# A change to a kernel

A Trainium2 kernel in raw Bass. Each change is traced through the code before it is run; then its result is given, and at the end why.

## The inputs

From the reference program:

~~~python
D_MODEL = 1024
BATCH = 1
SEQ = 256
DEPTH = 1
CHUNK = 64
HEAD_DIM = 64
N_HEADS_A = 8
N_HEADS_B = 8
D_A = N_HEADS_A * HEAD_DIM
D_B = N_HEADS_B * HEAD_DIM
D_MIX = D_A + D_B
N_LEFT_CHUNKS = 8
BAND_CHUNKS = N_LEFT_CHUNKS + 1
REL_CLIP = 128
Q_BLOCK = 128
D_FF = 2816
CONV_WIDTH = 3
LN_EPS = 1e-5
DEEPNORM_ALPHA = (2.0 * DEPTH) ** 0.25
DEEPNORM_BETA = (8.0 * DEPTH) ** -0.25
PROJ_COLS = 3 * D_A + N_HEADS_A + 3 * D_B
SPLITS = (D_A, 2 * D_A, 3 * D_A, 3 * D_A + N_HEADS_A,
          3 * D_A + N_HEADS_A + D_B, 3 * D_A + N_HEADS_A + 2 * D_B)
DEPTH_2 = 2
RET_HEADS = 4
RET_DK = 256
RET_DV = 512
RET_CHUNK = 128
MLA_HEADS = 8
MLA_NOPE = 128
MLA_ROPE = 64
MLA_V = 128
MLA_Q_RANK = 256
MLA_KV_RANK = 256
ATTN_Q_BLOCK = 128
MOBA_HEADS = 16
MOBA_DH = D_MODEL // MOBA_HEADS
MOBA_BLOCK = 256
MOBA_TOPK = 3
MOBA_Q_CHUNK = 32
ROPE_THETA = 10000.0
RMS_EPS = 1e-6
NEG = -1e30
DN_ALPHA = (2.0 * DEPTH_2) ** 0.25
DN_BETA = (8.0 * DEPTH_2) ** -0.25
N_ODD = DEPTH_2 // 2
def setup_inputs(seed=0):
    out = dict(first_inputs(seed))
    for name, value in second_inputs(seed + 1).items():
        if name != "x":
            out[name + "_2"] = value
    return out
def setup_inputs(seed=0):
    import zlib
    import numpy as np
    out = dict(_drawn_inputs(seed))
    spreads = {}
    factors = {'rel_bias': 3.554,
     'conv_b': 6.068,
     'ln2_b': 2.72,
     'q_norm_even_2': 8.0,
     'w_uq_even_2': 2.99,
     'kv_norm_even_2': 8.0}
    for name, (base, spread) in spreads.items():
        noise = np.random.default_rng([zlib.crc32(name.encode()), seed]).standard_normal(out[name].shape)
        drawn = base * np.exp(spread * noise) if base else spread * noise
        out[name] = __import__('jax').numpy.asarray(drawn.astype(out[name].dtype))
    for name, factor in factors.items():
        out[name] = (out[name] * factor).astype(out[name].dtype)
    return out
~~~

## The kernel

This version passes the check below. Parts that the changes do not touch are left out, as marked.

~~~python
from contextlib import ExitStack
import numpy as np
import concourse.bass as bass
from concourse import mybir
ALU = mybir.AluOpType
ACT = mybir.ActivationFunctionType
AX_X = mybir.AxisListType.X
F32 = mybir.dt.float32
F32R = mybir.dt.float32r
I32 = mybir.dt.int32
P = 128
S = 256
NT = S // P
D = 1024
# ... lines 15 to 23 left out
NEG = -1e30
# ... lines 25 to 28 left out
HD = 64
SCALE_64 = HD ** -0.5
# ... lines 31 to 36 left out
C2 = float(np.float32(0.0019350051879882812))
C3 = TWO_PI - C1 - C2
QA, KA, VA, FA, QB, KB, VB = 0, 512, 1024, 1536, 1544, 2056, 2568
RQ, RK, RV, RG, MQ, MKV, MKR, MG = 0, 1024, 2048, 4096, 6144, 6400, 6656, 6720
def chunks():
# ... lines 42 to 47 left out
    def feat(name, c0, s, half):
        add(f"{name}{half}", "F", 2, "X", k8, "act", ("copy_feat", name[0], s, half),
            ("w_in", None, cols(c0 + 256 * half, 256)))
    add("f", "F", 1, "X", k8, "dve", ("forget",), ("w_in", None, None))
    feat("kA", KA, 0, 0)
    feat("qA", QA, 0, 0)
    add("vA", "A", 4, "X", k8, "act", ("copy_tok", 0), ("w_in", None, cols(VA, 512)))
# ... lines 55 to 57 left out
    add("vB", "A", 4, "X", k8, "act", ("copy_tok", 1), ("w_in", None, cols(VB, 512)))
# ... lines 59 to 70 left out
    def mla(half):
        for a in (0, 1):
            add(f"mg{half}{a}", "F", 2, "X", k8, "dve", ("gate", 0, a),
                ("w_in_even", None, cols(MG + 512 * half + 256 * a, 256)), after_job=16 + 4 * half, at=2 + a)
# ... lines 75 to 131 left out
    at, held, n_act, n_dve, u = 0, [None] * 4, 0, 0, 0
    for c, ch in enumerate(out):
# ... lines 134 to 136 left out
        else:
            at = ch.get("at", (at + w - 1) // w * w % 4)
            ch["bank"], ch["before"] = at, {b: held[b] for b in range(at, at + w) if held[b] is not None}
            for b in range(at, at + w):
                held[b] = c
            at = (at + w) % 4
# ... lines 143 to 150 left out
CH = chunks()
BY = {ch["name"]: i for i, ch in enumerate(CH)}
PIECES = [(c, i) for c, ch in enumerate(CH) for i in range(ch["n"])]
NU = len(PIECES)
OVER = {}
for _first, _tiles, _before in (([("up01", 0), ("up01", 1), ("up01", 2), ("up01", 3)], (8, 12, 16, 20), None),
                                ([("rv0", _i) for _i in range(4)], (0, 4, 8, 12), "down"),
                                ([("mv0", _i) for _i in range(4)], (0, 4, 8, 12), "out2")):
    for (_c, _i), _t in zip(_first, _tiles):
        OVER[CH[BY[_c]]["u0"] + _i] = (_t, None if _before is None else CH[BY[_before]]["u0"] + 16)
RINGED = [u for u in range(NU) if u not in OVER]
RING_AT = {u: i for i, u in enumerate(RINGED)}
def slot_free(u):
    if u in OVER:
        return OVER[u][1]
    return RINGED[RING_AT[u] - RING] + 1 if RING_AT[u] >= RING else None
def piece_size(u):
    c, i = PIECES[u]
    return 512 if CH[c]["kind"] == "C" or (CH[c]["kind"], i) == ("Q1", 1) else PIECE
JOBS = []
for h in range(8):
    JOBS.append(dict(kind="fox", s=0, h=h, qk=["f", f"kA{h // 4}", f"qA{h // 4}"], v="vA", g=None, tile=h // 2))
for h in range(8):
    JOBS.append(dict(kind="band", s=1, h=h, qk=[f"kB{h // 4}", f"qB{h // 4}"], v="vB", g=None, tile=4 + h // 2))
for h in range(8):
    JOBS.append(dict(kind="mla", s=0, h=h % 4, qk=["kpe", f"mlaq{h // 4}", f"mlakv{h // 4}"], v=f"mlakv{h // 4}",
                     g=f"mg{h // 4}{h // 2 % 2}", tile=h))
# ... lines 178 to 185 stand in the diff
    return len(TJ) - 1
def plan():
    order, given, pending, turning = [], set(), [], []
    state = dict(hi=0, lo=0, credit=0)
    def emit(step, *gives):
        order.append(step)
        given.update(gives)
    def background():
        if pending and pending[0][0] <= given:
            _, steps, gives = pending.pop(0)
            for st in steps:
                emit(st)
            given.update(gives)
    def require(names):
        while not names <= given:
            if not pending[0][0] <= given:
# ... lines 202 to 319 left out
    emit(("bias",))
# ... lines 321 to 325 left out
    rest = norm_second(0, CH[BY["up01"]]["u0"] + 3)
    run("up01", 0, early=4, between=rest)
    first = [("turn", new_t(("up", t), ("conv", t), False, t, t, 2)) for t in (0, 1)]
    first = [first[0], ("conv", 0), first[1], ("conv", 1), ("gelu", 0)]
    for j in range(2, FT + 2):
        if j < FT:
            run(f"up{j}", 0, tail=first if j == 2 else ())
# ... lines 333 to 340 left out
    rest = norm_second(1, CH[BY["rv0"]]["u0"] + 4)
    run("rv0", 0, early=4, between=rest)
# ... lines 343 to 373 left out
    rest = norm_second(2, CH[BY["mv0"]]["u0"] + 4)
    run("mv0", 0, early=4, between=rest)
# ... lines 376 to 409 left out
for _s in ORDER:
    if _s[0] == "turn":
        d = TJ[_s[1]]["dst"]
        if d[0] == "S":
            for _i in range(TJ[_s[1]]["tiles"]):
                _seen[("S", d[1] + _i)] = ("turn", _s[1])
        elif d[0] == "X":
            _seen[d] = ("turn", _s[1])
        else:
            assert d[0] == "conv"
    elif _s[0] == "ylo":
        for _j in (_s[1], _s[1] + 1):
            _seen[("S", JOBS[_j]["tile"])] = ("y", _s[1] // 2)
    elif _s[0] == "mm":
        FILLED[_s] = dict(_seen)
MN_TURN = [_s[1] for _s in ORDER if _s[0] == "turn" and TJ[_s[1]]["src"][0] == "mn"]
# ... lines 426 to 432 stand in the diff
NCONST = _at
def constants():
    c = np.zeros((P, NCONST), np.float32)
    def put(name, a):
        c[:, CONST[name][0]:CONST[name][1]] = a
    q, k = np.arange(P)[:, None], np.arange(P)[None, :]
    tri = np.where(k <= q, 0.0, NEG).astype(np.float32)
# ... lines 440 to 450 stand in the diff
    put("freq", np.stack([1.0 / f64[p % 64 // 32 * 16 + p % 16], 1.0 / f256], 1).astype(np.float32))
    put("sign", np.where(p % 32 < 16, -1.0, 1.0)[:, None])
    return c
def decay_table():
    g = 1.0 - 2.0 ** (-5.0 - np.arange(4, dtype=np.float64))
    d = np.arange(S)[None, :] - np.arange(P)[:, None]
    t = np.where(d[None] >= 0, g[:, None, None] ** np.maximum(d, 0)[None], 0.0) / 16.0
    return np.ascontiguousarray(t.transpose(1, 0, 2)).astype(np.float32)
def build(nc, t):
    with ExitStack() as ctx:
        def sb(name, shape, dt=F32):
            return ctx.enter_context(nc.sbuf_tensor(name, shape, dt))
        def sem(name):
            return ctx.enter_context(nc.semaphore(name))
        raw = sb("raw", [P, RAW, PIECE])
# ... lines 466 to 471 left out
        res = sb("res", [P, NT, D])
        decay = sb("decay", [P, 4, S])
        ryb = sb("ryb", [P, NT, 512])
        cst = sb("cst", [P, NCONST])
        qT = [sb(f"qT{s}", [P, 4, S]) for s in (0, 1)]
        kT = [sb(f"kT{s}", [P, 4, S]) for s in (0, 1)]
        vv = [sb(f"v{s}", [P, NT, 512]) for s in (0, 1)]
        gate = sb("gate", [P, 2, NT, 512])
        qpeT = sb("qpeT", [P, 2, S])
        kpeT = sb("kpeT", [P, 1, S])
        rot = sb("rot", [P, NT, 512])
        rtmp = sb("rtmp", [P, NT, 512])
        pr = sb("pr", [P, 2, 3 * P])
        ptb = sb("ptb", [P, 2, 3 * P])
        yb = sb("yb", [P, 512])
# ... lines 487 to 494 stand in the diff
        bias = gate[:, :, :, :].rearrange("p s t n -> p (s t n)").rearrange("p (h k) -> p h k", h=8)
        conv = [vv[b][:, 0, :].rearrange("p (i s) -> p i s", i=2) for b in (0, 1)]
        gel = [vv[b][:, 1, 0:256] for b in (0, 1)]
        hh = [vv[b][:, 1, 256:512] for b in (0, 1)]
        gateT = gate[:, :, :, :].rearrange("p s t n -> p s (t n)").rearrange("p s (f q) -> p s f q", f=4)
        gb = gate[:, :, :, :].rearrange("p s t n -> p s (t n)")
        rgain = pr[:, :, :].rearrange("p b n -> p (b n)")[:, 0:512]
        ang = qT[0][:, 0:2, :]
        turns = qT[0][:, 2:4, :]
        wrap = qT[1][:, 0:2, :]
        sin_arg = kT[0][:, 0:2, :]
        cos_arg = kT[0][:, 2:4, :]
        posi = ptb[:, 0, 0:S].bitcast(I32)
        posf = ptb[:, 1, 0:S]
        latent = rot
# ... lines 510 to 519 left out
        def const(name):
            a, b = CONST[name]
            return cst[:, a:b]
        ident = const("ident")
        def home(u, parts):
            ring, over = ((w_hi, S_hi), (w_lo, S_lo))[parts == "lo"]
            if u in OVER:
                at = OVER[u][0]
                return over[:, at:at + 4, :].rearrange("p k s -> p (k s)")
            return ring[:, RING_AT[u] % RING, :]
        landed = [sem(f"landed{i}") for i in range(RAW)]
        hi_done, lo_done, w_used = sem("hi_done"), sem("lo_done"), sem("w_used")
        evac_act, evac_dve = sem("evac_act"), sem("evac_dve")
        t_ready, t_hi, t_lo = sem("t_ready"), sem("t_hi"), sem("t_lo")
        sc_ready, max_done, exp_done = sem("sc_ready"), sem("max_done"), sem("exp_done")
        pt_ready, pt_copied, o_ready, y_done = sem("pt_ready"), sem("pt_copied"), sem("o_ready"), sem("y_done")
        p_done, y_hi, y_lo = sem("p_done"), sem("y_hi"), sem("y_lo")
# ... lines 537 to 542 stand in the diff
        ang_done, sin_done, tab_done = sem("ang_done"), sem("sin_done"), sem("tab_done")
        z_ready, ln_ready = sem("z_ready"), sem("ln_ready")
        tap_act, tap_dve, gelu_done, h_done, h_hi, h_lo = (sem("tap_act"), sem("tap_dve"), sem("gelu_done"),
                                                           sem("h_done"), sem("h_hi"), sem("h_lo"))
        conv_done = sem("conv_done")
        pow_done, x_ready = sem("pow_done"), sem("x_ready")
        pow_in = sem("pow_in")
        mn_ready = sem("mn_ready")
        sq_done = sem("sq_done")
        half_ready = sem("half_ready")
        tile_done = sem("tile_done")
        th_done = sem("th_done")
        rope_done = sem("rope_done")
        rs_ready, rp_done, ro_ready, ry_done = sem("rs_ready"), sem("rp_done"), sem("ro_ready"), sem("ry_done")
        stored = sem("stored")
        qn_copied, kn_copied, raw_copied = sem("qn_copied"), sem("kn_copied"), sem("raw_copied")
        dve_chain, act_chain, pool_chain = sem("dve_chain"), sem("act_chain"), sem("pool_chain")
# ... lines 560 to 572 left out
        def chunk_waits(eng, c, banks):
            waits = {}
            for b in banks:
# ... lines 576 to 587 left out
                else:
                    who = evac_act if old["who"] == "act" else evac_dve
# ... lines 590 to 592 left out
        def wait_chunk_evac(eng, name):
            ch = CH[BY[name]]
            eng.wait_ge(evac_act if ch["who"] == "act" else evac_dve, ch["count"])
# ... lines 596 to 602 left out
        def bank_free(eng, step):
            for before in BANK_BEFORE[step]:
# ... lines 605 to 609 left out
                elif kind == "scores":
                    eng.wait_ge(max_done, n + 2)
# ... lines 612 to 628 left out
        def _(sp):
# ... lines 630 to 634 left out
            for step in ORDER:
                if step == ("load", "start"):
                    sp.dma_start(ident, t["const"][:, 0:P]).then_inc(ident_in, 16)
                    for tt, q in ((0, 0), (1, 0), (0, 1), (1, 1)):
                        sp.dma_start(res[:, tt, q * 512:(q + 1) * 512],
# ... lines 640 to 643 left out
                elif step[0] == "split_lo":
                    if len(step) == 2 and step[1] + RAW < NU:
                        load_piece(step[1] + RAW)
                    if step[1] == CH[BY["down"]]["u0"] - 24:
                        sp.wait_ge(y_lo, 8)
                        sp.dma_start(posi, t["positions_2"].partition_broadcast(P)).then_inc(pos_in, 16)
                    if step == ("split_lo", 0):
                        sp.dma_start(cst[:, P:], t["const"][:, P:]).then_inc(const_in, 16)
                        sp.dma_start(bforget, t["b_forget"]).then_inc(bf_in, 16)
                    elif step[1] == 4:
                        sp.dma_start(bias[:, :, :], t["bias"]).then_inc(bias_in, 16)
# ... lines 655 to 657 left out
                elif step == ("store",):
                    for i in range(2 * NT):
                        tt, q = divmod(i, 2)
                        sp.wait_ge(x_ready, 2 * NT * 3 + i + 1)
                        sp.dma_start(t["out"][0, tt * P:(tt + 1) * P, q * 512:(q + 1) * 512],
                                     res[:, tt, q * 512:(q + 1) * 512]).then_inc(stored, 16)
            sp.wait_ge(stored, 16 * 2 * NT)
        @block.tensor
        def _(pe):
# ... lines 667 to 681 left out
            def mm(step):
# ... lines 683 to 687 left out
                kind, b0, tiles = ch["kind"], ch["bank"], ch["tiles"]
# ... lines 689 to 704 left out
                if kind == "F":
                    wait_operand(step, ch, [("X", tt, part) for tt in range(NT)])
                    for k in range(4 * part, 4 * part + 4):
                        w = slice(k * P, (k + 1) * P)
                        last = three(acc[:, b0, i * S:(i + 1) * S], wh[:, w], wl[:, w], hi[:, k, :], lo[:, k, :],
                                     k == 0, k == KT - 1)
                elif ch.get("by_token"):
                    tt = part
                    wait_operand(step, ch, [("X", tt, 2 * i // 4)])
                    for e in range(2):
                        x = 2 * i + e
                        w = slice(e * 512, (e + 1) * 512)
                        last = three(acc[:, b0 + tt, :], hi[:, x, tt * P:(tt + 1) * P], lo[:, x, tt * P:(tt + 1) * P],
                                     wh[:, w], wl[:, w], x == 0, x == len(tiles) - 1)
                elif kind == "A":
# ... lines 720 to 722 left out
                    w = slice(part * 512, (part + 1) * 512)
# ... lines 724 to 726 left out
                elif kind in ("B", "C"):
# ... lines 728 to 730 left out
                    for nn in range(2) if whole else [step[3]]:
                        w = slice(nn * n, (nn + 1) * n)
# ... lines 733 to 740 left out
                elif i == 0:
                    wait_operand(step, ch, [("S", k) for k in tiles])
                    for f in (2 * part, 2 * part + 1):
                        for x, k in enumerate(tiles):
                            w = slice(x * 512 + f * P, x * 512 + f * P + P)
                            last = three(acc[:, b0 + f // 2, (f % 2) * S:(f % 2 + 1) * S], wh[:, w], wl[:, w],
                                         hi[:, k, :], lo[:, k, :], x == 0, x == 1)
                elif kind == "Q1":
                    for x, k in enumerate(tiles):
                        w = slice(x * 256 + part * P, x * 256 + part * P + P)
                        last = three(acc[:, b0 + 2, part * S:(part + 1) * S], wh[:, w], wl[:, w], hi[:, k, :], lo[:, k, :],
                                     x == 0, x == 1)
                else:
                    for x, k in enumerate(tiles):
                        w = slice(x * 512, x * 512 + 512)
                        last = three(acc[:, b0 + 2 + part, :], hi[:, k, part * P:(part + 1) * P],
                                     lo[:, k, part * P:(part + 1) * P], wh[:, w], wl[:, w], x == 0, x == 1)
                if part == 1 and (whole or step[3] == 1):
                    last.then_inc(w_used, 1)
            def scores(step):
                j = step[1]
                pair = (j, j + 1)
                s, kind = JOBS[j]["s"], JOBS[j]["kind"]
                for name in JOBS[j]["qk"] + JOBS[j + 1]["qk"]:
                    if BY[name] in ROPES:
# ... lines 766 to 773 stand in the diff
                    last = {}
                    for i in pair:
                        h, dst = JOBS[i]["h"], job[:, i % 2, c0:c0 + nk]
                        rows = slice(64 * (h % 2), 64 * (h % 2) + 64)
                        if kind == "mla":
# ... lines 779 to 793 stand in the diff
            def pt(step):
                j = step[1]
                pe.wait_ge(p_done, j + 1)
                bank_free(pe, step)
                for b in range(3):
                    last = nc.tensor.transpose(job[:, 2 + j % 2, b * P:(b + 1) * P], pr[:, j % 2, b * P:(b + 1) * P], ident)
                last.then_inc(pt_ready, 1)
            def pv(step):
                j = step[1]
                jb = JOBS[j]
                s, h = jb["s"], jb["h"]
                wait_chunk_evac(pe, jb["v"])
                pe.wait_ge(pt_copied, j + 2)
                bank_free(pe, step)
                if jb["kind"] == "mla":
                    for i in (0, 1):
                        b, v = ptb[:, (j + i) % 2, :], slice((h + i) * P, (h + i + 1) * P)
# ... lines 811 to 813 left out
                else:
                    for tt, q0, b0, n in ((0, 0, 0, S), (1, P, S, P)):
                        for i in (0, 1):
                            v = slice((h + i) * HD, (h + i + 1) * HD)
# ... lines 818 to 820 left out
            def turn(step):
# ... lines 822 to 826 left out
                if kind == "x":
# ... lines 828 to 833 left out
                    for i in range(4):
                        k = 4 * q + i
                        last = nc.tensor.transpose(out[:, i * P:(i + 1) * P], res[:, tt, k * P:(k + 1) * P], ident)
                else:
                    for tt in range(NT):
# ... lines 839 to 841 left out
                        elif kind == "up":
                            wait_chunk_evac(pe, "up01")
                            src = rot[:, tt, 2 * P * tj["src"][1]:]
                        else:
                            pe.wait_ge(ry_done, tj["src"][1] + 1)
                            src = ryb[:, tt, tj["src"][2] * P:]
                        for i in range(tj["tiles"]):
                            last = nc.tensor.transpose(out[:, i * S + tt * P:i * S + (tt + 1) * P],
                                                       src[:, i * P:(i + 1) * P], ident)
# ... lines 851 to 874 left out
            def warm(n):
                if n == 0:
                    pe.wait_ge(half_ready, 1)
                for _ in range((3, 4)[n]):
                    nc.tensor.matmul(acc[:, 3, 0:256], fox[:, 3, 0:P], fox[:, 3, :], start=True, stop=True)
# ... lines 880 to 915 left out
        def t_dest(n):
            tj = TJ[n]
            d, p = tj["dst"], place(n)
            if d[0] == "X":
                _, tt, q = d
                v = slice(tt * P, (tt + 1) * P)
                return (X_hi[:, 4 * q:4 * q + 4, v], X_lo[:, 4 * q:4 * q + 4, v], p.rearrange("p (k s) -> p k s", k=4))
            nt = tj["tiles"]
            src = p[:, 0:nt * S].rearrange("p (k s) -> p k s", k=nt)
            at = slice(d[-1], d[-1] + nt)
            if d[0] == "S":
                return S_hi[:, at, :], S_lo[:, at, :], src
            raise ValueError(d)
        @block.scalar
        def _(act):
            def split(u):
                n = piece_size(u)
# ... lines 933 to 938 stand in the diff
                    act.wait_ge(conv_in, 16)
                if j >= 2:
                    act.wait_ge(h_done, j - 1)
                return [nc.scalar.activation(conv[j % 2][:, i, :], up[:, i * S:(i + 1) * S], ACT.Identity,
                                             scale=cvp[:, 2, i, j:j + 1], bias=cvp[:, 3, i, j:j + 1]) for i in range(2)]
            def turn(n):
                if TJ[n]["src"][0] == "up":
                    act.wait_ge(t_ready, RANK[n] + 1)
                    first, last = taps(TJ[n]["src"][1], place(n))
                    first.then_inc(t_hi, 1)
                    last.then_inc(tap_act, 1)
                    return
                hi, _, src = t_dest(n)
                act.wait_ge(t_ready, RANK[n] + 1)
                nc.scalar.activation(hi, src, ACT.Copy).then_inc(t_hi, 1)
            def evac(c):
# ... lines 955 to 967 left out
                if kind == "copy_feat":
                    _, which, s, half = e
                    dst = (qT if which == "q" else kT)[s][:, 2 * half:2 * half + 2, :]
                    nc.scalar.activation(dst, acc[:, b0, :].rearrange("p (a s) -> p a s", a=2), ACT.Copy)\
                        .then_inc(evac_act, 1)
                elif kind == "up_tok":
                    nc.scalar.activation(rot[:, :, :], acc[:, b0:b0 + 2, :], ACT.Copy).then_inc(evac_act, 1)
# ... lines 975 to 989 left out
                elif kind == "rms":
# ... lines 991 to 993 left out
                    act.wait_ge(evac_dve, ch["count"])
# ... lines 995 to 999 left out
                elif kind == "forget":
                    act.wait_ge(z_ready, 1)
                    for i, (a, f, kw) in enumerate(((0, ACT.Abs, {}), (1, ACT.Exp, dict(scale=-1.0)),
                                                    (1, ACT.Ln, dict(bias=1.0)))):
                        nc.scalar.activation(fox[:, 1, :], fox[:, a, :], f, **kw).then_inc(ln_ready, 1)
# ... lines 1005 to 1010 left out
            def exp(j):
                act.wait_ge(max_done, j + 1)
# ... lines 1013 to 1015 left out
                nc.scalar.activation(pr[:, b, 0:P], pr[:, b, 0:P], ACT.Exp, bias=neg_max[:, b, 0:1], scale=-1.0,
                                     accum_out=rsum[:, b, 0:1])
                nc.scalar.activation(pr[:, b, P:3 * P], pr[:, b, P:3 * P], ACT.Exp, bias=neg_max[:, b, 1:2], scale=-1.0,
# ... lines 1019 to 1034 left out
            def gelu(j):
                if j < 2:
                    act.wait_ge(conv_done, j + 1)
                else:
                    act.wait_ge(evac_dve, CH[BY[f"up{j}"]]["count"])
# ... lines 1040 to 1044 left out
            for step in ORDER:
# ... lines 1046 to 1067 left out
                elif step[0] == "sines":
                    act.wait_ge(ang_done, 1)
                    sign = const("sign")
                    nc.scalar.activation(tab[:, 0, :, :], cos_arg, ACT.Sin)
                    nc.scalar.activation(tab[:, 1, 0, :], sin_arg[:, 0, :], ACT.Sin, scale=sign)
                    last = nc.scalar.activation(tab[:, 1, 1, :], sin_arg[:, 1, :], ACT.Sin)
                    last.then_inc(tab_done, 1)
        @block.vector
        def _(dve):
            chained = [0]
            def link(ins):
                chained[0] += 1
                ins.then_inc(dve_chain, 1)
                dve.wait_ge(dve_chain, chained[0])
# ... lines 1082 to 1093 left out
            def rope(c):
# ... lines 1095 to 1104 left out
                cos = tab[:, 0, int(wide), :].unsqueeze(1).to_broadcast([P, nt, S])
                if wide:
                    sin = tab[:, 1, 1, :]
                    nc.vector.tensor_tensor(part[:, 0, :], x[:, 1, :], sin, ALU.mult)
                    nc.vector.tensor_tensor(part[:, 1, :], x[:, 0, :], sin, ALU.mult)
                else:
                    nc.vector.stream_shuffle(part, x, [i ^ 16 for i in range(32)])
                nc.vector.tensor_tensor(out, x, cos, ALU.mult).then_inc(evac_dve, 1)
                dve.wait_ge(evac_dve, ch["count"])
# ... lines 1114 to 1116 left out
                else:
                    link(nc.vector.tensor_tensor(part, part, tab[:, 1, 0, :].unsqueeze(1).to_broadcast([P, nt, S]), ALU.mult))
                    nc.vector.tensor_tensor(out, out, part, ALU.add).then_inc(rope_done, 1)
            def convolve(j, up):
                dve.wait_ge(tap_act, j + 1)
                for lag in (1, 2):
                    for i in range(2):
                        o = conv[j % 2][:, i, lag:S]
                        last = nc.vector.scalar_tensor_tensor(o, up[:, i * S:i * S + S - lag], cvp[:, 2 - lag, i, j:j + 1], o,
                                                              ALU.mult, ALU.add)
                    if lag == 1:
                        link(last)
                return last
            def evac(c):
# ... lines 1131 to 1140 left out
                elif kind == "gate" and len(e) == 3:
                    dve.wait_ge(th_done, GATE.index(c) + 1)
                    g = gateT[:, e[1], 2 * e[2]:2 * e[2] + 2, :]
                    nc.vector.scalar_tensor_tensor(g, g, 1.0, acc[:, b0, :].rearrange("p (a s) -> p a s", a=2),
                                                   ALU.add, ALU.mult).then_inc(evac_dve, 1)
                elif kind == "gate":
                    dve.wait_ge(th_done, GATE.index(c) + 1)
                    nc.vector.scalar_tensor_tensor(gate[:, e[1], :, :], gate[:, e[1], :, :], 1.0, acc[:, b0:b0 + 2, :],
                                                   ALU.add, ALU.mult).then_inc(evac_dve, 1)
                elif kind == "norm":
                    norm_last(c)
                elif kind == "rms":
                    nc.vector.tensor_copy(latent[:, 1, :].rearrange("p (x n) -> p x n", x=2), acc[:, b0 + 2:b0 + 4, 0:256])\
                        .then_inc(evac_dve, 1)
                    dve.wait_ge(evac_dve, ch["count"])
                    dve.wait_ge(raw_copied, 1)
                    dve.wait_ge(sq_done, 1)
                    dve.wait_ge(rg_in, 16)
                    nc.vector.tensor_scalar(rstd_in[:, 0:4], ssq, 1.0 / 256, RMS_EPS, ALU.mult, ALU.add).then_inc(pow_in, 1)
                    dve.wait_ge(pow_done, POW.index(("rms",)) + 1)
                    for tt in range(NT):
                        for x in range(2):
                            v = slice(x * 256, (x + 1) * 256)
                            last = nc.vector.scalar_tensor_tensor(latent[:, tt, v], latent[:, tt, v],
                                                                  rstd[:, 2 * tt + x:2 * tt + x + 1], rgain[:, v],
                                                                  ALU.mult, ALU.mult)
                        last.then_inc(mn_ready, 1)
                elif kind == "forget":
                    dve.wait_ge(bf_in, 16)
                    nc.vector.tensor_scalar(fox[:, 0, :], acc[:, b0, 0:S], bforget, None, ALU.add).then_inc(z_ready, 1)
                    dve.wait_ge(z_ready, 1)
                    dve.wait_ge(ln_ready, 3)
# ... lines 1173 to 1187 stand in the diff
                band = const("band").unsqueeze(1).to_broadcast([P, 8, P])
                nc.vector.tensor_scalar(bias[:, :, 0:P], bias[:, :, 0:P], 1.0 / SCALE_64, None, ALU.mult)
                link(nc.vector.scalar_tensor_tensor(bias[:, :, P:S], bias[:, :, P:S], 1.0 / SCALE_64, band, ALU.mult, ALU.add))
            def soft(j):
                jb = JOBS[j]
                b = j % 2
                dve.wait_ge(sc_ready, j + 1)
                if j >= 2:
                    dve.wait_ge(pt_ready, j - 1)
                sc = job[:, b, 0:3 * P]
# ... lines 1198 to 1206 stand in the diff
            def norm(j):
                b = j % 2
                dve.wait_ge(exp_done, j + 1)
                link(nc.vector.reciprocal(rinv[:, b, :], rsum[:, b, :]))
                nc.vector.tensor_scalar(pr[:, b, 0:P], pr[:, b, 0:P], rinv[:, b, 0:1], None, ALU.mult)
                nc.vector.tensor_scalar(pr[:, b, P:3 * P], pr[:, b, P:3 * P], rinv[:, b, 1:2], None, ALU.mult)\
                    .then_inc(p_done, 1)
            def yout(j):
                jb = JOBS[j]
                if not jb["g"]:
                    return
                _, _, y = y_dest(j)
                dve.wait_ge(o_ready, j // 2 + 1)
                dve.wait_ge(y_lo, j // 2)
                wait_chunk_evac(dve, JOBS[j + 1]["g"])
                if jb["kind"] == "mla":
                    o, g = job[:, 3, :].rearrange("p (k s) -> p k s", k=2), gateT[:, jb["s"], jb["h"]:jb["h"] + 2, :]
                else:
                    o, g = job[:, 3, 0:S], gateT[:, jb["s"], jb["h"] // 2, :]
                nc.vector.scalar_tensor_tensor(y, o, 0.5, g, ALU.mult, ALU.mult).then_inc(y_done, 1)
# ... lines 1227 to 1234 left out
            def angles(g):
                if g == 0:
                    dve.wait_ge(pos_in, 16)
                    link(nc.vector.tensor_copy(posf, posi))
                    for e in range(2):
                        last = nc.vector.tensor_scalar(ang[:, e, :], posf, const("freq")[:, e:e + 1], None, ALU.mult)
                    link(last)
                elif g == 1:
                    link(nc.vector.tensor_scalar(turns, ang, 1.0 / TWO_PI, MAGIC, ALU.mult, ALU.add))
                    link(nc.vector.tensor_scalar(turns, turns, MAGIC, None, ALU.subtract))
                    link(nc.vector.scalar_tensor_tensor(ang, turns, -C1, ang, ALU.mult, ALU.add))
                elif g == 2:
                    for cc in (C2, C3):
                        link(nc.vector.scalar_tensor_tensor(ang, turns, -cc, ang, ALU.mult, ALU.add))
                    nc.vector.tensor_scalar(sin_arg, ang, PI_SAFE, -PI_SAFE, ALU.min, ALU.max)
                    link(nc.vector.tensor_scalar(cos_arg, ang, PI_HALF, None, ALU.add))
                else:
                    link(nc.vector.tensor_scalar(wrap, cos_arg, PI_SAFE, -TWO_PI, ALU.is_gt, ALU.mult))
                    link(nc.vector.tensor_tensor(cos_arg, cos_arg, wrap, ALU.add))
                    nc.vector.tensor_scalar(cos_arg, cos_arg, PI_SAFE, -PI_SAFE, ALU.min, ALU.max).then_inc(ang_done, 1)
            def norm_sum(c, tt, q):
                ch = CH[c]
                last = nc.vector.scalar_tensor_tensor(
                    res[:, tt, q * 512:(q + 1) * 512], res[:, tt, q * 512:(q + 1) * 512],
                    ALPHA1 if ch["evac"][1] < 2 else ALPHA2, acc[:, ch["bank"] + 2 * tt + q, :], ALU.mult, ALU.add)
                if (tt, q) == (1, 1):
                    last.then_inc(evac_dve, 1)
                    dve.wait_ge(evac_dve, ch["count"])
                else:
                    link(last)
                return nc.vector.bn_stats(stats[:, tt, q, :], res[:, tt, q * 512:(q + 1) * 512])
            def norm_variance(tt):
                link(nc.vector.bn_aggr(mv[:, tt, :], stats[:, tt, :, :]))
                nc.vector.tensor_scalar(rstd_in[:, tt:tt + 1], mv[:, tt, 1:2], LN_EPS, None, ALU.add).then_inc(pow_in, 1)
            def norm_first(c):
                dve.wait_ge(first_done, CH[c]["evac"][1] + 1)
                norm_sum(c, 0, 0)
                link(norm_sum(c, 0, 1))
                norm_variance(0)
            def norm_half(c):
                dve.wait_ge(half_done, CH[c]["evac"][1] + 1)
                link(norm_sum(c, 1, 0))
            def norm_last(c):
                link(norm_sum(c, 1, 1))
                norm_variance(1)
            def norm_mean(l, tt, q):
                v = slice(q * 512, (q + 1) * 512)
                dve.wait_ge(ln_g_in, 16 * (l + 1))
                last = nc.vector.scalar_tensor_tensor(res[:, tt, v], res[:, tt, v], mv[:, tt, 0:1], gb[:, 1, v],
                                                      ALU.subtract, ALU.mult)
                if q == 1:
                    link(last)
            def norm_scale(l, tt, q):
                v = slice(q * 512, (q + 1) * 512)
                dve.wait_ge(ln_b_in, 16 * (l + 1))
                dve.wait_ge(pow_done, POW.index(("norm", l, tt)) + 1)
                nc.vector.scalar_tensor_tensor(res[:, tt, v], res[:, tt, v], rstd[:, tt:tt + 1], gb[:, 0, v],
                                               ALU.mult, ALU.add).then_inc(x_ready, 1)
            def ret_s(r):
# ... lines 1294 to 1299 left out
                nc.vector.tensor_tensor(ptb[:, r % 2, 0:S], job[:, 0, 0:S], decay[:, r, :], ALU.mult)
                nc.vector.tensor_tensor(ptb[:, r % 2, S:S + P], job[:, 0, S:S + P], decay[:, r, 0:P], ALU.mult)\
                    .then_inc(rp_done, 1)
            def ret_o(r):
# ... lines 1304 to 1306 left out
                link(last)
                for tt in range(NT):
                    last = nc.vector.bn_aggr(mv[:, tt, :], stats[:, tt, 0, :])
                link(last)
                nc.vector.tensor_scalar(rstd_in[:, 0:2], mv[:, :, 1], LN_EPS, 4.0, ALU.add, ALU.mult).then_inc(pow_in, 1)
# ... lines 1312 to 1314 left out
                for tt in range(NT):
                    last = nc.vector.tensor_scalar(ryb[:, tt, :], job[:, 1 + tt, :], mv[:, tt, 0:1], rstd[:, tt:tt + 1],
                                                   ALU.subtract, ALU.mult)
                link(last)
                wait_chunk_evac(dve, f"rg{r}")
                nc.vector.tensor_tensor(ryb[:, :, :], ryb[:, :, :], gate[:, 1 - r % 2, :, :], ALU.mult).then_inc(ry_done, 1)
            for step in ORDER:
                if step == ("split_lo", 0, 0):
                    dve.wait_ge(half_hi, 1)
                    nc.vector.tensor_tensor(w_lo[:, 0, 0:512], raw[:, 0, 0:512], w_hi[:, 0, 0:512].bitcast(F32),
                                            ALU.subtract).then_inc(half_lo, 1)
                elif step == ("split_lo", 0):
                    dve.wait_ge(hi_done, 1)
                    nc.vector.tensor_tensor(w_lo[:, 0, 512:1024], raw[:, 0, 512:1024], w_hi[:, 0, 512:1024].bitcast(F32),
                                            ALU.subtract).then_inc(lo_done, 1)
                elif step[0] == "split_lo":
                    split(step[1])
                elif step[0] == "turn":
                    turn(step[1])
# ... lines 1334 to 1339 stand in the diff
                elif step[0] == "norm":
                    norm(step[1])
                elif step[0] == "yout":
                    yout(step[1])
                elif step[0] == "ylo":
                    ylo(step[1])
                elif step[0] == "conv":
                    convolve(step[1], job[:, step[1], :]).then_inc(conv_done, 1)
                elif step[0] == "h_split":
                    h_split(step[1])
                elif step[0] == "angles":
                    angles(step[1])
                elif step[0] == "norm_first":
                    norm_first(BY[("out1", "down", "out2", "out3")[step[1]]])
                elif step[0] == "norm_half":
                    norm_half(BY[("out1", "down", "out2", "out3")[step[1]]])
# ... lines 1356 to 1361 left out
                elif step[0] == "ret_o":
                    ret_o(step[1])
        @block.gpsimd
        def _(pool):
            nc.gpsimd.memset(fox[:, 3, :], 1.0).then_inc(half_ready, 1)
            nc.gpsimd.memset(half_neg, -0.5).then_inc(pool_chain, 1)
            pool.wait_ge(pool_chain, 1)
            def power(key, a, b):
                i = POW.index(key)
                pool.wait_ge(pow_in, i + 1)
                nc.gpsimd.tensor_tensor(rstd[:, a:b], rstd_in[:, a:b], half_neg[:, 0:b - a], ALU.pow).then_inc(pow_done, 1)
            chained = [1]
            for step in ORDER:
                if step[0] == "evac":
                    e = CH[step[1]]["evac"]
                    if e[0] == "norm":
# ... lines 1378 to 1383 stand in the diff
                    power(("ret", step[1]), 0, 2)
                elif step[0] == "gelu":
                    j = step[1]
                    pool.wait_ge(gelu_done, j + 1)
                    if j >= 2:
                        pool.wait_ge(h_lo, j - 1)
                    nc.gpsimd.tensor_tensor(hh[j % 2], conv[j % 2][:, 0, :], gel[j % 2], ALU.mult).then_inc(h_done, 1)
                elif step[0] == "load" and step[1] == "ln":
                    l = step[2]
                    pool.wait_ge(*((max_done, 16), (x_ready, 2 * NT), (ry_done, 3), (y_lo, 16))[l])
                    pool.dma_start(gb[:, 1, :], t["ln_gain"][l].partition_broadcast(P)).then_inc(ln_g_in, 16)
                    pool.wait_ge(*((max_done, 16), (x_ready, 2 * NT), (ry_done, 4), (y_lo, 20))[l])
                    pool.dma_start(gb[:, 0, :], t["ln_bias"][l].partition_broadcast(P)).then_inc(ln_b_in, 16)
                elif step == ("load", "even"):
                    pool.wait_ge(y_lo, 8)
                    pool.dma_start(rgain, t["rms_gain"].partition_broadcast(P)).then_inc(rg_in, 16)
def lay_out(inputs):
    a = {k: np.asarray(v) for k, v in inputs.items()}
# ... lines 1402 to 1412 stand in the diff
        key = name if name in ("w_in", "w_out", "w_up", "w_down") else name + "_2"
        m = forget if ch["name"] == "f" else a[key][0]
        m = m if cols is None else m[:, cols]
        m = m.reshape(m.shape[0] // P, P, -1)
        if rows is not None:
            m = m[rows]
        kind = ch["kind"]
        if kind == "F":
            block = m[:, :, i * P:(i + 1) * P]
        elif kind == "A":
            block = m[2 * i:2 * i + 2]
        elif kind in ("B", "C"):
            block = m[i:i + 1]
        else:
            block = m[:, :, 0:512] if i == 0 else m[:, :, 512:]
        block = block.transpose(1, 0, 2).reshape(P, -1)
        assert block.shape[1] == piece_size(u)
        w[u, :, 0:block.shape[1]] = block
    at = np.minimum(P + np.arange(P)[:, None] - np.arange(S)[None, :], 128) + 128
    cw = np.concatenate([a["conv_w"][0], a["conv_b"]], 0)
    return {
        "w": w,
        "const": constants(),
        "decay": decay_table(),
        "x": a["x"],
        "b_forget": b_forget,
        "bias": a["rel_bias"][0][:, at].transpose(1, 0, 2),
        "conv": cw.reshape(4, 2, FT, P).transpose(3, 0, 1, 2),
        "positions_2": a["positions_2"].reshape(S),
        "rms_gain": np.concatenate([a["q_norm_even_2"][0], a["kv_norm_even_2"][0]]),
        "ln_gain": np.stack([a["ln1_g"][0], a["ln2_g"][0], a["ln_g_2"][0], a["ln_g_2"][1]]),
        "ln_bias": np.stack([a["ln1_b"][0], a["ln2_b"][0], a["ln_b_2"][0], a["ln_b_2"][1]]),
    }
def kernel(**inputs):
# ... lines 1447 to 1450 left out
    for name, a in lay_out(inputs).items():
        a = np.ascontiguousarray(a)
        arrays[f"in_{name}"] = a
        t[name] = nc.dram_tensor(f"in_{name}", a.shape, mybir.dt.from_np(a.dtype), kind="ExternalInput").ap()
    t["out"] = nc.dram_tensor("out_0", (1, S, D), F32, kind="ExternalOutput").ap()
# ... lines 1456 to 1458 left out
~~~

## The check

Each version is built for the chip and then run in the instruction-level simulator with its race detector on. The run must end, and the outputs must be finite and agree with the reference within bounds. A version can fail by a data race, a semaphore race, a deadlock, NaN or inf, wrong values, a read of memory that it has not written, or a refusal by the build. The simulator fills memory that was never written with NaN and refuses most reads of bytes that still belong to an earlier tile.

## Change 1, to the kernel above

~~~diff
--- before.py
+++ after.py
@@ -178,8 +178,6 @@
 for h in range(16):
     JOBS.append(dict(kind="moba", s=1 - h // 8, h=h % 8, qk=[f"mk{h // 8}{h // 4 % 2}", f"mq{h // 8}{h // 4 % 2}"], v=f"mv{h // 8}",
                      g=f"mgt{h // 8}{h // 4 % 2}", tile=h // 2))
-def cum_row(h):
-    return 64 * (h % 2) + 32 * (h // 2 % 2)
 TJ = []
 def new_t(src, dst, split, bank, needs, tiles=1):
     TJ.append(dict(src=src, dst=dst, split=split, bank=bank, needs=needs, tiles=tiles))
@@ -426,7 +424,7 @@
 RET_TURN = {r: max((n for n in RANK if TJ[n]["src"][:2] == ("ry", r)), key=RANK.get) for r in range(4)}
 CONST = {}
 _at = 0
-for _name, _n in (("ident", P), ("causal", 3 * P), ("band", P), ("cumA", 4), ("cumB", 4),
+for _name, _n in (("ident", P), ("causal", 3 * P), ("band", P),
                   ("freq", 2), ("sign", 1)):
     CONST[_name] = (_at, _at + _n)
     _at += _n
@@ -440,11 +438,6 @@
     put("ident", np.eye(P, dtype=np.float32))
     put("causal", np.concatenate([tri, np.zeros((P, P), np.float32), tri], 1))
     put("band", np.where(k // 64 <= q // 64, 0.0, NEG).astype(np.float32))
-    r = np.arange(P)[:, None] % 32
-    g = np.arange(2)[None, :]
-    big = np.float32(1.0 / SCALE_64)
-    put("cumA", np.concatenate([(r == 2 * g) * big, (r == 2 * g + 1) * np.float32(1)], 1))
-    put("cumB", np.concatenate([(r == 2 * g + 1) * -big, (r == 2 * g) * np.float32(1)], 1))
     p = np.arange(P)
     f64 = np.float32(10000.0) ** (np.arange(0, 64, 2, dtype=np.float32) / np.float32(64))
     f256 = np.float32(10000.0) ** np.linspace(0, 1, 128, dtype=np.float32)
@@ -487,8 +480,9 @@
         small = sb("small", [P, 96])
         tab = sb("tab", [P, 2, 2, S])
         cvp = sb("cvp", [P, 4, 2, FT])
-        cumA = rot[:, 0, :].rearrange("p (g s) -> p g s", g=2)
-        cumB = rot[:, 1, :].rearrange("p (g s) -> p g s", g=2)
+        decays = res[:, :, :].rearrange("p t (h s) -> p (t h) s", s=S)
+        corner = ryb[:, :, :].rearrange("p t (h n) -> p (t h) n", n=P)
+        cum_dram = nc.dram_tensor("cum", (8, S), F32, kind="Internal").ap()
         acc = ctx.enter_context(nc.psum_tensor("acc", [P, 8, 512], F32))
         job = acc[:, 4:8, :]
         fox = rtmp[:, :, :].rearrange("p t (a s) -> p (t a) s", a=2)
@@ -537,6 +531,7 @@
         const_in, ident_in, bias_in = sem("const_in"), sem("ident_in"), sem("bias_in")
         half_landed, half_hi, half_lo = sem("half_landed"), sem("half_hi"), sem("half_lo")
         x_in = [sem(f"x_in{i}") for i in range(2 * NT)]
+        cum_done, cum_out = sem("cum_done"), sem("cum_out")
         pos_in, bf_in, conv_in = sem("pos_in"), sem("bf_in"), sem("conv_in")
         ln_g_in, ln_b_in, even_in, rg_in = sem("ln_g_in"), sem("ln_b_in"), sem("even_in"), sem("rg_in")
         first_done, half_done = sem("first_done"), sem("half_done")
@@ -766,8 +761,6 @@
                         pe.wait_ge(rope_done, ROPES.index(BY[name]) + 1)
                     elif CH[BY[name]]["evac"][0] != "forget":
                         wait_chunk_evac(pe, name)
-                if kind == "fox":
-                    wait_chunk_evac(pe, "f")
                 bank_free(pe, step)
                 for tt, c0, nk in ((0, 0, P), (1, P, S)):
                     q = slice(tt * P, (tt + 1) * P)
@@ -779,15 +772,12 @@
                             nc.tensor.matmul(dst, qT[s][:, h, q], kT[s][:, h, 0:nk], start=True, stop=False)
                         else:
                             last[i] = nc.tensor.matmul(dst, qT[s][rows, h // 2, q], kT[s][rows, h // 2, 0:nk],
-                                                       start=True, stop=kind != "fox")
+                                                       start=True, stop=True)
                     for i in pair:
                         h, dst = JOBS[i]["h"], job[:, i % 2, c0:c0 + nk]
                         rows = slice(64 * (h % 2), 64 * (h % 2) + 64)
                         if kind == "mla":
                             last[i] = nc.tensor.matmul(dst, qpeT[rows, h // 2, q], kpeT[rows, 0, 0:nk], start=False, stop=True)
-                        elif kind == "fox":
-                            r = slice(cum_row(h), cum_row(h) + 4)
-                            last[i] = nc.tensor.matmul(dst, cumA[r, h // 4, q], cumB[r, h // 4, 0:nk], start=False, stop=True)
                     if tt == 1:
                         for i in pair:
                             last[i].then_inc(sc_ready, 1)
@@ -933,6 +923,8 @@
                 act.wait_ge(landed[u % RAW], 16 * (u // RAW + 1))
                 if slot_free(u) is not None:
                     act.wait_ge(w_used, slot_free(u))
+                elif u in OVER:
+                    act.wait_ge(max_done, 8)
                 nc.scalar.activation(home(u, "hi")[:, 0:n], raw[:, u % RAW, 0:n], ACT.Copy).then_inc(hi_done, 1)
             def taps(j, up):
                 if j == 0:
@@ -1173,15 +1165,15 @@
                     link(nc.vector.scalar_tensor_tensor(fox[:, 2, :], fox[:, 0, :], 0.0, fox[:, 1, :], ALU.min, ALU.subtract))
                     dve.wait_ge(half_ready, 1)
                     link(nc.vector.tensor_tensor_scan(fox[:, 0, :], fox[:, 3, :], fox[:, 2, :], 0.0, ALU.mult, ALU.add))
-                    dve.wait_ge(const_in, 16)
-                    for g in range(2):
-                        for o, name in ((cumA, "cumA"), (cumB, "cumB")):
-                            k = const(name)
-                            last = nc.vector.tensor_scalar(o[:, g, :], fox[:, 0, :], k[:, g:g + 1], k[:, 2 + g:3 + g],
-                                                           ALU.mult, ALU.add)
-                    last.then_inc(evac_dve, 1)
+                    nc.vector.tensor_scalar(fox[:, 2, :], fox[:, 0, :], -1.0 / SCALE_64, None, ALU.mult).then_inc(evac_dve, 1)
                 elif kind == "conv":
                     convolve(e[1], acc[:, b0, :]).then_inc(evac_dve, 1)
+            def fox_mask():
+                dve.wait_ge(cum_out, 16)
+                dve.wait_ge(const_in, 16)
+                tri = const("causal")[:, 0:P].unsqueeze(1).to_broadcast([P, 8, P])
+                nc.vector.tensor_tensor(corner, decays[:, :, 0:P], tri, ALU.add)
+                link(nc.vector.tensor_tensor(decays[:, :, P:S], decays[:, :, P:S], tri, ALU.add))
             def rel_bias():
                 dve.wait_ge(bias_in, 16)
                 dve.wait_ge(const_in, 16)
@@ -1198,9 +1190,11 @@
                 scale = SCALE_MLA if jb["kind"] == "mla" else SCALE_64
                 if j == 0:
                     dve.wait_ge(const_in, 16)
-                band = jb["kind"] == "band"
-                first = bias[:, jb["h"], P:S] if band else const("causal")[:, 0:P]
-                rest = bias[:, jb["h"], :] if band else const("causal")[:, P:3 * P]
+                first, rest = const("causal")[:, 0:P], const("causal")[:, P:3 * P]
+                if jb["kind"] == "band":
+                    first, rest = bias[:, jb["h"], P:S], bias[:, jb["h"], :]
+                elif jb["kind"] == "fox":
+                    first, rest = corner[:, jb["h"], :], decays[:, jb["h"], :]
                 nc.vector.tensor_tensor_reduce(pr[:, b, 0:P], sc[:, 0:P], first, -scale, 3e38, ALU.add, ALU.min, neg_max[:, b, 0:1])
                 nc.vector.tensor_tensor_reduce(pr[:, b, P:3 * P], sc[:, P:3 * P], rest, -scale, 3e38, ALU.add, ALU.min,
                                                neg_max[:, b, 1:2]).then_inc(max_done, 1)
@@ -1334,6 +1328,7 @@
                 elif step[0] == "evac":
                     evac(step[1])
                 elif step[0] == "bias":
+                    fox_mask()
                     rel_bias()
                 elif step[0] == "soft":
                     soft(step[1])
@@ -1378,6 +1373,11 @@
                         power(("norm", e[1], 1), 1, 2)
                     elif e[0] == "rms":
                         power(("rms",), 0, 4)
+                    elif e[0] == "forget":
+                        wait_chunk_evac(pool, "f")
+                        pool.dma_start(cum_dram, fox[0:8, 2, :]).then_inc(cum_done, 16)
+                        pool.wait_ge(cum_done, 16)
+                        pool.dma_start(decays, cum_dram.partition_broadcast(P)).then_inc(cum_out, 16)
                 elif step[0] == "norm_first":
                     power(("norm", step[1], 0), 0, 1)
                 elif step[0] == "ret_o":
@@ -1402,11 +1402,8 @@
     w = np.zeros((NU, P, PIECE), np.float32)
     forget = np.zeros((D, P), np.float32)
     b_forget = np.zeros((P, 1), np.float32)
-    for h in range(8):
-        for r in (0, 1):
-            at = cum_row(h) + 2 * (h // 4) + r
-            forget[:, at] = a["w_in"][0][:, FA + h]
-            b_forget[at, 0] = a["b_forget"][0][h]
+    forget[:, 0:8] = a["w_in"][0][:, FA:FA + 8]
+    b_forget[0:8, 0] = a["b_forget"][0]
     for u, (c, i) in enumerate(PIECES):
         ch = CH[c]
         name, rows, cols = ch["pick"]
~~~

### Trace

1. Hunks in order.
 - `cum_row` is removed. It gave the row placement of the forget heads.
 - `cumA` and `cumB` leave `CONST`, and their two `put` calls go. `NCONST` shrinks by 8.
 - The views `cumA`/`cumB` of `rot` go. New are `decays` (a view of `res`, [128, 8, 256]), `corner` (a view of `ryb`, [128, 8, 128]) and the DRAM tensor `cum_dram` [8, 256].
 - Semaphores `cum_done` and `cum_out` are added.
 - `scores` loses the wait on chunk "f" and the fox accumulation matmul. The first matmul now has `stop=True`.
 - ACT's `split` waits `max_done >= 8` for OVER pieces without a predecessor (up01, S tiles 8 to 23).
 - The forget evacuation now ends with a write of `fox[:, 2, :]`.
 - `fox_mask` is new on DVE. `soft` takes `corner`/`decays` for fox, and step "bias" calls `fox_mask` first.
 - gpsimd gets two DMAs: `fox[0:8, 2, :]` to DRAM, then a broadcast to `decays`.
 - `lay_out` puts the eight forget columns at 0 to 7.

2. Constants and layout. `const("causal")` is P to 4P, `band` follows, then `freq` and `sign`. The remaining names are looked up through `CONST`, so no literal index goes stale. `forget[:, 0:8]` takes eight columns FA to FA+7 and `b_forget[0:8, 0]` takes eight values. Partition h of `fox` then belongs to head h, which agrees with `fox[0:8, 2, :]`. This closes.

3. Arithmetic of the mask. The old term was (cum_q - cum_k)/SCALE_64. The new term is only -cum_k/SCALE_64, from `nc.vector.tensor_scalar(fox[:, 2, :], fox[:, 0, :], -1.0 / SCALE_64, ...)`. Does dropping cum_q matter? It is constant along a row of softmax, and the row extreme goes into `neg_max` and is taken off by the `bias` of `exp`, so it cancels. For tile 0, `corner` holds keys 0 to 127 plus the triangle. For tile 1, `decays[:, h, :]` holds keys 0 to 127 plain and 128 to 255 with the triangle. Both fit `sc[:, 0:P]` and `sc[:, P:3P]`. The fox scores are right.

4. Scores on the PE. With the fox matmul gone, the remaining matmul has `start=True, stop=True`, so every job bank gets a complete group. The removed wait on "f" guarded `cumA`/`cumB`, which no longer exist. Band jobs already ended there, and MLA still has its second matmul. This closes.

5. DMA chain. Pool executes `wait_chunk_evac(pool, "f")`, and the DVE op with `evac_dve` is the one that writes `fox[:, 2, :]`. `cum_done` reaches 16 and is waited on before the broadcast read of `cum_dram`. The Trainium skill's DMA page says that the completion semaphore at its full increment is the ordering available between dependent DMAs, and that wait is there. `cum_out` reaches 16 once, with one DMA in flight on it. `decays` [128, 8, 256] matches a broadcast [8, 256]. No semaphore race appears.

6. `fox_mask` order. It waits `cum_out` 16 and `const_in` 16. `corner` reads columns 0:P, and the second op rewrites columns P:S in place, so the two do not overlap. The last op is linked, and the linked ops of `rel_bias` follow. Whether ("bias",) stands after the evacuation of f and before soft 0 rests on lines left out of `plan`. If it stood before that evacuation, DVE would wait for itself; no printed line shows that.

7. ACT's new wait. `max_done` 8 means all eight fox softs have run. It protects S tiles 8 to 23 from up01 pieces 0 to 3. No fox operand in the printed code sits there: `decays` is on `res` and `corner` on `ryb`. The wait is therefore redundant. Whether it could block depends on where up01's splits stand in ORDER; they precede the feed-forward chunk and are plausibly after the fox jobs.

8. Question: is `ryb` free during the fox jobs? The printed users are `ret_o` and the "ry" turns, both in the second layer, long after. It is free.

9. Question: is `res` free? SP loads x into it at start: `sp.dma_start(res[:, tt, q * 512:(q + 1) * 512], ...`. The PE reads it in `turn` of kind "x" with `nc.tensor.transpose(..., res[:, tt, k * P:(k + 1) * P], ident)`. Those transposes precede the f matmul, which needs `[("X", tt, part) for tt in range(NT)]` for both parts, and that precedes the evacuation and the DMA. The overwrite is thus ordered after the transposes; no race there.

10. The later reader is `norm_sum` for out1: `res[:, tt, ...] , ALPHA1 ..., acc[...], ALU.mult, ALU.add`. It takes the residual x from `res`. Who writes x back between `cum_out` and this? No hunk adds a reload, and the printed x load belongs to step ("load", "start"). Small sections of SP's queue are left out, but they belong to the version where `res` was still intact and had no need of a reload. The residual is therefore the decay table.

11. What stands in `res` then. `res[:, t, :]` is heads 4t to 4t+3, each 256 wide. The second 128 columns of each carry `tri`, which is NEG = -1e30 wherever k > q. For partition 0 that is 127 of every 256 columns; for partition 64, 63 of them; only partition 127 has none.

12. Follow the numbers into the norm. `norm_sum(c, 0, 0)` forms ALPHA1 * -1e30 + acc, about -1.2e30, which is finite. `bn_stats` on those 512 columns mixes about -1.2e30 with small numbers. Deviations near 6e29 square to about 3.5e59, past the fp32 limit of 3.4e38. The variance (or the sum of squares) overflows to inf, and inf - inf would give NaN if it is formed by difference. `norm_variance` then adds LN_EPS to inf and writes `rstd_in`.

13. Does it stay visible? `rstd` by power -0.5 of inf is 0, so under one formula the output rows collapse to the bias, finite but wrong; under the other they are NaN. Either way inf stands in `stats`/`mv`/`rstd_in` for 127 of 128 partitions before any output is stored. DVE order puts the norm after all softs that read `decays`, so this happens on every schedule.

14. Weighing. The mask arithmetic, DRAM round trip and semaphores hold. The certain fault is that `decays` occupies `res` while x is still owed to the first residual, with -1e30 entries squared in `bn_stats`. Inf on the way is met first; plain wrong values are the alternative if the overflow goes unnoticed and rstd becomes 0. A wait cycle around ("bias",) stays possible but unshown. The forecast is a failure with a non-finite value at the first layer norm.

Verdict before the run: it produces NaN or inf (chance of passing: 4 in 100).

### Result

The version produced NaN or inf.

~~~text
NonfiniteError: small has 506 nonfinite elements, 32.94270833333333%
~~~

## Trying a fix

Steps 10 to 13 found this fault. The message's `small`, with 506 nonfinite elements, likely holds the `bn_stats` results of `res`. `decays` needs other storage: S tiles 8 to 15, which the change's wait `max_done` 8 already protects, leave x intact without a reload.

~~~diff
--- before.py
+++ after.py
@@ -481,5 +481,5 @@
         tab = sb("tab", [P, 2, 2, S])
         cvp = sb("cvp", [P, 4, 2, FT])
-        decays = res[:, :, :].rearrange("p t (h s) -> p (t h) s", s=S)
+        decays = S_hi[:, 8:16, :].bitcast(F32)
         corner = ryb[:, :, :].rearrange("p t (h n) -> p (t h) n", n=P)
         cum_dram = nc.dram_tensor("cum", (8, S), F32, kind="Internal").ap()
~~~

The residual keeps x, so the first norm no longer squares -1e30. The view has the same [128, 8, 256] shape, and ACT writes these tiles for `up01` only after eight fox softs. The risks are the left-out declaration of `S_hi`, a build rule on plain float32 writes to storage that matmuls read in another format, and a wait cycle if the `up01` splits stand early. The existing wait makes this place the likely intended one. Chance of passing: 85 in 100.

The patched version was refused by the build.

~~~text
DOES NOT COMPILE: [INTERNAL_ERROR] [NCC_INLA001] Unhandled exception with message: === BIR verification failed ===
Reason: Instruction output is consumed by FP32r matmult I-1305 but is not rounded to FP32r
Instruction: I-7722
Opcode: TensorTensor
Instruction Source: (TensorTensor: I-7722)Source Kernel "kernel:"File "kernel.py",line 1176
Output index: 0
Argument AP:
Access Pattern: [[6144,128],[256,8],[1,128]]
Offset: 2176
Memory Location: {S_hi}@SB<0,102528>(128x24576)#Internal DebugInfo: <S_hi||[128, 24, 256]>
[cut]
~~~

### A second try, on top of the first

The diagnosis stands; the patch fell short, refused before any run. Instruction `I-7722`, a `TensorTensor` at line 1176, writes `S_hi` from offset 2176, which is 8 * 256 + 128: the in-place `decays[:, :, P:S]` add of `fox_mask`. Its float32 output is unrounded, while `FP32r` matmult `I-1305` consumes `S_hi`. The message is cut. Rounding the table would change the mask's values, and `S_lo` likely meets the same rule. A repair has to keep the table in plain float32 storage and still deliver x to the first residual. `res` is such storage, so `decays` returns there. Pool loads x again once `max_done` reaches 8, after the last fox read of `decays`, and `norm_first` waits for both loads.

~~~diff
--- before.py
+++ after.py
@@ -481,5 +481,5 @@
         tab = sb("tab", [P, 2, 2, S])
         cvp = sb("cvp", [P, 4, 2, FT])
-        decays = S_hi[:, 8:16, :].bitcast(F32)
+        decays = res[:, :, :].rearrange("p t (h s) -> p (t h) s", s=S)
         corner = ryb[:, :, :].rearrange("p t (h n) -> p (t h) n", n=P)
         cum_dram = nc.dram_tensor("cum", (8, S), F32, kind="Internal").ap()
@@ -532,5 +532,5 @@
         half_landed, half_hi, half_lo = sem("half_landed"), sem("half_hi"), sem("half_lo")
         x_in = [sem(f"x_in{i}") for i in range(2 * NT)]
-        cum_done, cum_out = sem("cum_done"), sem("cum_out")
+        cum_done, cum_out, x_back = sem("cum_done"), sem("cum_out"), sem("x_back")
         pos_in, bf_in, conv_in = sem("pos_in"), sem("bf_in"), sem("conv_in")
         ln_g_in, ln_b_in, even_in, rg_in = sem("ln_g_in"), sem("ln_b_in"), sem("even_in"), sem("rg_in")
@@ -1263,4 +1263,5 @@
             def norm_first(c):
                 dve.wait_ge(first_done, CH[c]["evac"][1] + 1)
+                dve.wait_ge(x_back, 16 * NT)
                 norm_sum(c, 0, 0)
                 link(norm_sum(c, 0, 1))
@@ -1379,4 +1380,7 @@
                         pool.wait_ge(cum_done, 16)
                         pool.dma_start(decays, cum_dram.partition_broadcast(P)).then_inc(cum_out, 16)
+                        pool.wait_ge(max_done, 8)
+                        for tt in range(NT):
+                            pool.dma_start(res[:, tt, :], t["x"][0, tt * P:(tt + 1) * P, :]).then_inc(x_back, 16)
                 elif step[0] == "norm_first":
                     power(("norm", step[1], 0), 0, 1)
~~~

The first version built with the table on `res`, so the refusal goes. The eighth `max_done` follows the last fox read, and the two loads bring `x_back` to 32 before the residual. Pool has no printed duty that the fox jobs need while it waits. Left-out lines carry the risk: another reader of `res`, one more semaphore against the limit, or a second fault behind the NaN. Chance of passing: 86 in 100.

The patched version passed the check.

The passing run confirms that returning x to `res` before the first residual cures the fault; the patched version was not run on a chip. It gives up the broadcast as Pool's last duty in the forget step: Pool now waits for `max_done` 8 and loads x a second time. The first try rested on guesses at left-out lines, the declaration of `S_hi` among them. ACT's `max_done` wait for `up01` guards no printed fox operand, but no run shows this version without it.

## Why change 1 failed

The deciding rule comes from the code: x must stand in `res` when the out1 residual reads it. Before the change, no printed line wrote `res` between the x load and that residual, and the forget operands `cumA` and `cumB` were views of `rot`. A chip would lose x too; the Trainium skill's VectorE page gives that engine fp32 compute, so it has no wider range for the squares.

The trace in hindsight. Steps 9 to 12 decided it, and they hold. Step 11 rightly singles out partition 127 as the clean one.

Step 10 guessed that the left-out SP lines hold no reload; the first result supports that, and the version whose patch adds a reload passed. Step 6's open doubt about a cycle at ("bias",) is settled, since the run reached the first norm. Step 7's "plausibly after the fox jobs" was a guess; the patched version keeps that wait and did not hang. Step 8's view that `ryb` is free agrees with the same run. Step 13's order of the norm after the softs rests on left-out lines of `plan`. Its alternative of zeroed rows was not seen, because the check stopped at nonfinite elements in `small`.

To carry over. When a change places a scratch table over an existing buffer, list the later reads of that buffer's old contents, the residual add included, as well as checking the new table's own semaphores. The old contents must outlast those reads or be restored before them. Where the table holds -1e30, follow it into any squaring statistic. Before moving the table, check also which matmuls consume the new storage and in what format.
